# A change to a kernel

A Trainium2 kernel in Tile for eight cores. Each change is traced through the code before it is run; then its result is given, and at the end why.

## The inputs

From the reference program:

~~~python
D_MODEL = 2048
BATCH = 1
SEQ = 512
DEPTH = 2
CHUNK = 64
N_MEM = 256
N_A_LAYERS = DEPTH // 2
N_B_LAYERS = DEPTH - N_A_LAYERS
D_RNN = 3 * D_MODEL // 4
RNN_BLOCK = 128
N_RNN_BLOCKS = D_RNN // RNN_BLOCK
CONV_WIDTH = 4
LRU_C = 8.0
SB_HEAD_DIM = 128
D_SB = 3 * D_MODEL // 4
N_SB_HEADS = D_SB // SB_HEAD_DIM
N_MEM_HEADS = 4
MEM_HEAD_DIM = 128
D_MEM = N_MEM_HEADS * MEM_HEAD_DIM
D_MIX = D_RNN + D_MEM
Q_BLOCK = 128
EPS = 1e-6
kernel_name = "yoco_rglru_stickbreaking_memory_trunk"
_drawn_inputs = setup_float32
def setup_float32(seed: int = 0) -> dict:
    key = jax.random.key(0)
    ks = jax.random.split(key, 24)
    f32 = jnp.float32
    def normal(k, shape, scale):
        return jax.random.normal(k, shape, f32) * scale
    def gain(k, shape):
        return 1.0 + 0.02 * jax.random.normal(k, shape, f32)
    a_pow = jax.random.uniform(ks[13], (N_A_LAYERS, D_RNN), f32, 0.9, 0.999)
    s = a_pow ** (1.0 / LRU_C)
    lru_lambda = jnp.log(s) - jnp.log1p(-s)
    return {
        "x": normal(ks[0], (BATCH, SEQ, D_MODEL), 1.0),
        "mem": normal(ks[1], (BATCH, N_MEM, D_MODEL), 1.0),
        "mem_norm": gain(ks[2], (D_MODEL,)),
        "w_mem_kv": normal(ks[3], (DEPTH, D_MODEL, 2 * D_MEM), D_MODEL ** -0.5),
        "norm_a": gain(ks[4], (N_A_LAYERS, D_MODEL)),
        "w_in_a": normal(ks[5], (N_A_LAYERS, D_MODEL, 2 * D_RNN + 2 * D_MEM), D_MODEL ** -0.5),
        "conv_w": normal(ks[6], (N_A_LAYERS, CONV_WIDTH, D_RNN), CONV_WIDTH ** -0.5),
        "conv_b": normal(ks[7], (N_A_LAYERS, D_RNN), 0.01),
        "w_rec_gate": normal(ks[8], (N_A_LAYERS, N_RNN_BLOCKS, RNN_BLOCK, RNN_BLOCK), RNN_BLOCK ** -0.5),
        "b_rec_gate": normal(ks[9], (N_A_LAYERS, D_RNN), 0.01),
        "w_in_gate": normal(ks[10], (N_A_LAYERS, N_RNN_BLOCKS, RNN_BLOCK, RNN_BLOCK), RNN_BLOCK ** -0.5),
        "b_in_gate": normal(ks[11], (N_A_LAYERS, D_RNN), 0.01),
        "lru_lambda": lru_lambda,
        "w_out_a": normal(ks[12], (N_A_LAYERS, D_MIX, D_MODEL), D_MIX ** -0.5),
        "kv_norm": gain(ks[14], (D_MODEL,)),
        "w_kv": normal(ks[15], (D_MODEL, 2 * D_SB), D_MODEL ** -0.5),
        "norm_b": gain(ks[16], (N_B_LAYERS, D_MODEL)),
        "w_in_b": normal(ks[17], (N_B_LAYERS, D_MODEL, 2 * D_SB + 2 * D_MEM), D_MODEL ** -0.5),
        "w_out_b": normal(ks[18], (N_B_LAYERS, D_SB + D_MEM, D_MODEL), (D_SB + D_MEM) ** -0.5),
        "final_norm": gain(ks[19], (D_MODEL,)),
    }
def setup_float32(seed=0):
    import zlib
    import numpy as np
    out = dict(_drawn_inputs(seed))
    spreads = {}
    factors = {'mem_norm': 8.0,
     'norm_a': 6.601,
     'b_rec_gate': 8.0,
     'b_in_gate': 8.0,
     'kv_norm': 8.0,
     'norm_b': 8.0,
     'final_norm': 2.916}
    for name, (base, spread) in spreads.items():
        noise = np.random.default_rng([zlib.crc32(name.encode()), seed]).standard_normal(out[name].shape)
        drawn = base * np.exp(spread * noise) if base else spread * noise
        out[name] = __import__('jax').numpy.asarray(drawn.astype(out[name].dtype))
    for name, factor in factors.items():
        out[name] = (out[name] * factor).astype(out[name].dtype)
    return out
def setup_inputs():
    return {k: jnp.asarray(v).astype(jnp.bfloat16) for k, v in setup_float32(0).items()}
~~~

## The kernel

This version passes the check below.

~~~python
import ml_dtypes
import numpy as np
import concourse.bass as bass
import concourse.tile as tile
from concourse import mybir
BF = mybir.dt.bfloat16
F32 = mybir.dt.float32
H = mybir.dt.float16
ALU = mybir.AluOpType
AF = mybir.ActivationFunctionType
AX = mybir.AxisListType
D = 2048
EPS = 1e-6
SCALE = 128 ** -0.5
ALL8 = ("core_a", "core_b", "hbm")
CH = [(0, 256), (256, 256)]
GRP = [[0, 1], [2], [3]]
def input_shard_spec():
    return {
        "w_mem_kv": ("core_a", None, ("core_b", "hbm")),
        "w_out_a": (None, None, ALL8),
        "w_out_b": (None, None, ALL8),
        "final_norm": (ALL8,),
    }
def kernel(tc, ins, outs):
    nc = tc.nc
    with (
        tc.sbuf_pool(name="per", bufs=1) as per,
        tc.sbuf_pool(name="wk", bufs=2) as wk,
        tc.psum_pool(name="ps", bufs=2) as ps,
    ):
        E = mybir.EngineType
        with tc.manual_schedule(engines={E.PE, E.Activation, E.DVE, E.Pool, E.SP}):
            body(tc, nc, ins, outs[0], per, wk, ps)
def run(g):
    for _ in g:
        pass
def weave(main, bg):
    main, bg = iter(main), iter(bg)
    budget = 0
    done = False
    for w in main:
        budget -= w
        while budget <= 0 and not done:
            n = next(bg, None)
            if n is None:
                done = True
            else:
                budget += n
    if not done:
        run(bg)
def chain(*gs):
    for g in gs:
        yield from g
def body(tc, nc, ins, out, per, wk, ps):
    V, S, G, PE = nc.vector, nc.scalar, nc.gpsimd, nc.tensor
    def P(shape, dt, name):
        return per.tile(shape, dt, name=name)
    def acc(name):
        return ps.tile([128, 2, 256], F32, name=name, tag="acc", bufs=2)
    def misc(shape, dt, name):
        return ps.tile(shape, dt, name=name, tag="misc", bufs=2)
    def obank(name):
        return ps.tile([128, 2, 128], F32, name=name, tag="oo", bufs=2)
    def tp(shape, name, dt=H):
        return ps.tile(shape, dt, name=name, tag="tp", bufs=2)
    pid = nc.sync.partition_id()
    hi = pid // 6
    off_x = nc.sync.snap(pid * 256 + hi * 1536)
    off_g = nc.sync.snap(pid * 256 + hi * 512 + 1536)
    off_k = nc.sync.snap(pid % 6 * 256)
    off_v = nc.sync.snap(off_k + 1536)
    off_b = nc.sync.snap(pid % 6 * 2)
    off_d = nc.sync.snap(pid * 256)
    off_s = nc.sync.snap(pid * 128)
    par = PE.snap(PE.partition_id() % 2)
    eye = np.eye(128, dtype=np.float32)
    later = np.where(np.arange(128)[None, :] >= np.arange(128)[:, None], -1e20, 0.0)
    cbt = nc.inline_tensor(np.concatenate([eye, later], axis=1).astype(ml_dtypes.bfloat16), "cbt")
    sel = np.zeros((8, 128, 4), np.float32)
    for r in range(8):
        rec = 1.0 if r < 6 else 0.0
        sel[r, :, 0] = -rec / 16.0
        sel[r, :, 1] = (1.0 - rec) * 0.5
        sel[r, :, 2] = rec * -0.5
    selt = nc.inline_tensor(sel.reshape(1024, 4), "selt")
    consts = P([128, 256], BF, "consts")
    S.dma_start(out=consts[:], in_=cbt[:, :])
    ident, nmask = consts[:, 0:128], consts[:, 128:256]
    selc = P([128, 4], F32, "selc")
    def nat(name):
        return wk.tile([128, D], BF, name=name, tag="nat", bufs=4)
    def W(name):
        return P([128, 16, 256], BF, name)
    def kview(ap):
        return ap.rearrange("(k p) n -> p k n", p=128)
    last = []
    def load(dst, src):
        i = nc.sync.dma_start(out=dst, in_=src)
        if len(last) >= 4:
            tc.add_manual_dep(i.ins, last[-4].ins.name,
                              mybir.DependencyInfo(mybir.DependencyClass.Sync, mybir.DependencyReason.DATA),
                              reason="keep the DMA queues short")
        last.append(i)
    def load_w(w, view, step=4):
        for k in range(0, 16, step):
            load(w[:, k:k + step, :], view[:, k:k + step, :])
    def load_t(t, view):
        for j in range(2):
            load(t[:, 1024 * j:1024 * j + 1024], view[:, 1024 * j:1024 * j + 1024])
    xf, mf = ins["x"][0], ins["mem"][0]
    wmk = wk.tile([128, 16, 256], BF, name="wmk", tag="wmk", bufs=1)
    wax, wag, woa = W("wax"), W("wag"), W("woa")
    raw = {n: W(n) for n in ("wkk", "wkv", "wbq", "wbg")}
    wkk, wkv, wbq, wbg = (raw[n][:].bitcast(H) for n in ("wkk", "wkv", "wbq", "wbg"))
    xo = P([128, 4, 256], BF, "xo")
    wri = P([128, 2, 2, 128], BF, "wri")
    fg = P([128, 256], BF, "fg")
    pt = P([128, 128], BF, "pt")
    ptb = P([16, 128], BF, "ptb")
    V.memset(pt[:], 0.0)
    for i, n in enumerate(["norm_a", "mem_norm", "kv_norm", "norm_b"]):
        v = ins[n][0] if len(ins[n].shape) == 2 else ins[n][:]
        S.dma_start(out=pt[16 * i:16 * i + 16, :], in_=v.rearrange("(k p) -> k p", p=128))
    mt = [nat(f"mt{i}") for i in range(2)]
    xt = [nat(f"xt{i}") for i in range(2)]
    wmv = kview(ins["w_mem_kv"][0])
    wia = kview(ins["w_in_a"][0])
    load(mt[0][:, 0:1024], mf[0:128, 0:1024])
    load(mt[1][:, 0:1024], mf[128:256, 0:1024])
    load(mt[0][:, 1024:2048], mf[0:128, 1024:2048])
    load(mt[1][:, 1024:2048], mf[128:256, 1024:2048])
    load_w(wmk, wmv)
    for i in range(2):
        load_t(xt[i], xf[128 * i:128 * i + 128, :])
    row = 0
    for w in range(4):
        nc.sync.dma_start(out=ptb[row:row + 2, :],
                          in_=ins["conv_w"][0, w, bass.ds(off_k, 256)].rearrange("(u p) -> u p", u=2))
        row += 2
    for n in ["conv_b", "b_rec_gate", "b_in_gate", "lru_lambda"]:
        nc.sync.dma_start(out=ptb[row:row + 2, :],
                          in_=ins[n][0, bass.ds(off_k, 256)].rearrange("(u p) -> u p", u=2))
        row += 2
    load_w(wax, wia[:, :, bass.ds(off_x, 256)])
    nc.sync.dma_start(out=selc[:], in_=selt[bass.ds(off_s, 128), :])
    nc.sync.dma_start(out=wri[:, 0], in_=ins["w_rec_gate"][0, bass.ds(off_b, 2)].rearrange("u p n -> p u n"))
    nc.sync.dma_start(out=wri[:, 1], in_=ins["w_in_gate"][0, bass.ds(off_b, 2)].rearrange("u p n -> p u n"))
    load_w(wag, wia[:, :, bass.ds(off_g, 256)])
    for i in range(2, 4):
        xt.append(nat(f"xt{i}"))
        load_t(xt[i], xf[128 * i:128 * i + 128, :])
    kvv = kview(ins["w_kv"][:, :])
    wib = kview(ins["w_in_b"][0])
    load_w(raw["wkk"], kvv[:, :, bass.ds(off_k, 256)])
    load_w(woa, kview(ins["w_out_a"][0]))
    load(xo[:], xf[:, bass.ds(off_d, 256)].rearrange("(a p) n -> p a n", p=128))
    load_w(raw["wbq"], wib[:, :, bass.ds(off_x, 256)])
    load_w(raw["wkv"], kvv[:, :, bass.ds(off_v, 256)])
    load_w(raw["wbg"], wib[:, :, bass.ds(off_g, 256)])
    load(fg[:], ins["final_norm"][:].partition_broadcast(128))
    identh = P([128, 128], H, "identh")
    ident32 = P([128, 128], F32, "ident32")
    ones32 = P([128, 128], F32, "ones32")
    ones1 = P([128, 1], BF, "ones1")
    mhalf = P([128, 2], F32, "mhalf")
    V.memset(ones32[:], 1.0)
    V.memset(ones1[:], 1.0)
    V.memset(mhalf[:], -0.5)
    V.tensor_copy(out=ident32[:], in_=ident)
    V.tensor_copy(out=identh[:], in_=ident)
    GA, GM, GK, GB, CW, CB, BR, LAM = 0, 16, 32, 48, 64, 72, 74, 78
    prm_ps = tp([128, 64], "prm_ps", BF)
    PE.transpose(prm_ps[:], pt[0:64, :], ident[0:64, 0:64])
    prm = P([128, 128], F32, "prm")
    V.tensor_copy(out=prm[:, 0:64], in_=prm_ps[:])
    hb = P([128, 4], F32, "hb")
    lam = prm[:, LAM:LAM + 2]
    la1, la2, sp = P([128, 2], F32, "la1"), P([128, 2], F32, "la2"), P([128, 2], F32, "sp")
    c1, c2 = P([128, 2], F32, "c1"), P([128, 2], F32, "c2")
    cdg = P([128, 8, 128], BF, "cdg")
    def lru_params():
        t = tp([128, 16], "prm_ps2", BF)
        PE.transpose(t[:], ptb[:], ident[0:16, 0:16])
        V.tensor_copy(out=prm[:, 64:80], in_=t[:])
        S.activation(la1[:], lam, AF.Abs)
        S.activation(la2[:], la1[:], AF.Exp, scale=-1.0)
        S.activation(la1[:], la2[:], AF.Ln, bias=1.0)
        V.tensor_scalar(hb[:], prm[:, BR:BR + 4], 0.5, None, op0=ALU.mult)
        V.tensor_scalar(sp[:], lam, -1.0, 0.0, op0=ALU.mult, op1=ALU.max)
        for i in range(8):
            V.tensor_scalar(cdg[:, i, :], ident, prm[:, CW + i:CW + i + 1], None, op0=ALU.mult)
        V.tensor_add(sp[:], sp[:], la1[:])
        V.tensor_scalar(c1[:], sp[:], -8.0, None, op0=ALU.mult)
        V.tensor_scalar(c2[:], sp[:], -4.0, None, op0=ALU.mult)
    kvall = P([128, 8, 512], H, "kvall")
    yall = [P([128, 8, 2 * n], H, f"yall{c}") for c, (_, n) in enumerate(CH)]
    hall = [P([128, 8, 2 * n + 2 * (n // 128)], H, f"hall{c}") for c, (_, n) in enumerate(CH)]
    shared = [kvall] + yall + hall
    def half(t, g):
        f = t[:].rearrange("p r n -> p (r n)")
        w = t.shape[1] * t.shape[2] // 2
        return f[:, w * g:w * g + w].rearrange("p (r n) -> p r n", r=8)
    ydst = [yall[0][:], half(yall[1], 0), half(yall[1], 1)]
    fdst = [hall[0][:], half(hall[1], 0), half(hall[1], 1)]
    def split(dst, src):
        d = dst.rearrange("p (t s) -> p t s", s=2)
        V.tensor_scalar(d[:, :, 0], src, 1.0 / D, None, op0=ALU.mult)
        V.scalar_tensor_tensor(d[:, :, 1], src, 1.0 / D, d[:, :, 0], op0=ALU.mult, op1=ALU.subtract)
    def rstd_of(ssq, n, name, scale=1.0):
        ms = wk.tile([128, 2], F32, name=f"ms_{name}", tag="ms")
        rs = P([128, 2], F32, f"rs_{name}")
        V.tensor_scalar(ms[:, 0:n], ssq, scale, EPS, op0=ALU.mult, op1=ALU.add)
        G.tensor_tensor(rs[:, 0:n], ms[:, 0:n], mhalf[:, 0:n], op=ALU.pow)
        return rs
    def rows(rs, nt, name):
        dg = wk.tile([128, 2, 128], F32, name=f"dg{name}", tag="sq")
        rp = misc([128, 256], F32, f"rp{name}")
        for t in range(nt):
            V.tensor_scalar(dg[:, t, :], ident32[:], rs[:, t:t + 1], None, op0=ALU.mult)
            PE.matmul(rp[:, 128 * t:128 * t + 128], lhsT=ones32[:], rhs=dg[:, t, :], start=True, stop=True)
        R = wk.tile([128, 256], F32, name=f"R{name}", tag="R")
        S.activation(R[:, 0:128 * nt], rp[:, 0:128 * nt], AF.Copy)
        return R
    def sumsq(tiles, name):
        ssq = wk.tile([128, 2], F32, name=f"ssq_{name}", tag="ssq")
        d0 = wk.tile([128, D], BF, name=f"dump0_{name}", tag="tr")
        S.activation(d0[:], tiles[0][:], AF.Square, accum_out=ssq[:, 0:1])
        d1 = wk.tile([128, D], BF, name=f"dump1_{name}", tag="tr")
        V.scalar_tensor_tensor(d1[:], tiles[1][:], 1.0, tiles[1][:], op0=ALU.mult, op1=ALU.mult,
                               accum_out=ssq[:, 1:2])
        return rstd_of(ssq[:], 2, name, 1.0 / D)
    def transposes(tiles, gain, dst, name):
        for k0 in range(0, 16, 4):
            t = tp([128, 4, 256], f"tp_{name}{k0}", BF)
            for k in range(4):
                for i in range(2):
                    PE.transpose(t[:, k, 128 * i:128 * i + 128],
                                 tiles[i][:, 128 * (k0 + k):128 * (k0 + k) + 128], ident)
                yield 1
            for k in range(4):
                gcol = prm[:, gain + k0 + k:gain + k0 + k + 1]
                if k0 % 8:
                    S.activation(dst[:, k0 + k, :], t[:, k, :], AF.Copy, scale=gcol)
                else:
                    V.tensor_scalar(dst[:, k0 + k, :], t[:, k, :], gcol, None, op0=ALU.mult)
    def proj(a, w, src, n):
        for u in range(2):
            for k in range(16):
                PE.matmul(a[:, u, 0:n], lhsT=w[:, k, 128 * u:128 * u + 128], rhs=src(k),
                          start=(k == 0), stop=(k == 15))
                yield 1
    def mem_attend(qs, layer, name, res):
        sc = []
        for u in range(2):
            s = misc([128, 2, 256], F32, f"ms_{name}{u}")
            for t in range(2):
                PE.matmul(s[:, t, :], lhsT=qs[u][:, 128 * t:128 * t + 128],
                          rhs=kvall[:, bass.ds(par + 4 * layer, 1), 256 * u:256 * u + 256].rearrange("p a n -> p (a n)"),
                          start=True, stop=True)
            sc.append(s)
        yield 4
        ps_ = []
        for u in range(2):
            mx = wk.tile([128, 2], F32, name=f"mx_{name}{u}", tag="mx")
            V.tensor_reduce(mx[:], sc[u][:], axis=AX.X, op=ALU.max)
            V.tensor_scalar(mx[:], mx[:], -SCALE, None, op0=ALU.mult)
            p = wk.tile([128, 2, 256], H, name=f"p_{name}{u}", tag="p")
            l = wk.tile([128, 2], F32, name=f"l_{name}{u}", tag="l")
            for t in range(2):
                S.activation(p[:, t, :], sc[u][:, t, :], AF.Exp, bias=mx[:, t:t + 1], scale=SCALE,
                             accum_out=l[:, t:t + 1])
            ps_.append((p, l))
        yield 12
        for u in range(2):
            p, l = ps_[u]
            V.reciprocal(l[:], l[:])
            for t in range(2):
                V.tensor_scalar(p[:, t, :], p[:, t, :], l[:, t:t + 1], None, op0=ALU.mult)
        yield 6
        for u in range(2):
            p, l = ps_[u]
            pT = tp([128, 2, 256], f"pT_{name}{u}")
            for t in range(2):
                for m in range(2):
                    PE.transpose(pT[:, m, 128 * t:128 * t + 128], p[:, t, 128 * m:128 * m + 128], identh)
            pTs = wk.tile([128, 2, 256], H, name=f"pTs_{name}{u}", tag="pTs")
            V.tensor_copy(out=pTs[:], in_=pT[:])
            res.append(pTs)
        yield 8
    with tc.collective(
        replica_groups=[list(range(8))], shared_outs=[t[:] for t in shared], sems=5 + 2 * len(GRP)
    ) as cc:
        free = list(cc.sems)
        def gather(dst, src):
            s = free.pop(0)
            inc = cc.remote_dma_broadcast_einops(dst, src, remote_sem=s, repeat="R p f -> S p R f")
            return lambda: cc.wait_inc(s, inc, acquire=[dst])
        mT = wk.tile([128, 16, 256], H, name="mT", tag="uT")
        run(transposes(mt, GM, mT, "m"))
        rm = rows(sumsq(mt, "m"), 2, "m")
        am = acc("am")
        run(proj(am, wmk, lambda k: mT[:, k, :], 256))
        kvo = P([128, 512], H, "kvo")
        for u in range(2):
            V.tensor_mul(kvo[:, 256 * u:256 * u + 256], am[:, u, :], rm[:])
        wob = wk.tile([128, 16, 256], BF, name="wob", tag="wmk", bufs=1)
        load_w(wob, kview(ins["w_out_b"][0]))
        got_kv = gather(kvall[:], kvo[:])
        vms = P([128, 2, 2, 2, 128], H, "vms")
        def mem_values(layer):
            t = tp([128, 2, 2, 128], f"vt{layer}")
            for u in range(2):
                for m in range(2):
                    PE.transpose(t[:, u, m, :],
                                 kvall[:, bass.ds(par + 4 * layer + 2, 1), 256 * u + 128 * m:256 * u + 128 * m + 128]
                                 .rearrange("p a n -> p (a n)"), identh)
            V.tensor_scalar(vms[:, layer], t[:], selc[:, 1:2], None, op0=ALU.mult)
        xh = P([128, 2, 3 + 512], H, "xh")
        V.memset(xh[:, :, 0:3], 0.0)
        hprev = [None, None]
        ctx = [dict() for _ in CH]
        def a_in(c):
            t0, n = CH[c]
            d = ctx[c]
            uT = wk.tile([128, 16, 256], H, name=f"uT{c}", tag="uT")
            yield from transposes(xt[2 * c:2 * c + 2], GA, uT, f"x{c}")
            R = d["R"] = rows(sumsq(xt[2 * c:2 * c + 2], f"x{c}"), 2, f"x{c}")
            ax = acc(f"ax{c}")
            yield from proj(ax, wax, lambda k: uT[:, k, :], n)
            for u in range(2):
                V.tensor_mul(xh[:, u, 3 + t0:3 + t0 + n], ax[:, u, :], R[:])
            ag = acc(f"ag{c}")
            yield from proj(ag, wag, lambda k: uT[:, k, :], n)
            gr = wk.tile([128, 2, 256], F32, name=f"gra{c}", tag="gr")
            for u in range(2):
                V.tensor_mul(gr[:, u, :], ag[:, u, :], R[:])
            d["gr"] = gr
        def a_chain(c):
            t0, n = CH[c]
            d = ctx[c]
            xc = wk.tile([128, 2, 256], H, name=f"xc{c}", tag="xc")
            for u in range(2):
                cv = misc([128, 256], F32, f"cv{c}{u}")
                for w in range(4):
                    PE.matmul(cv[:], lhsT=cdg[:, 2 * w + u, :], rhs=xh[:, u, t0 + w:t0 + w + n],
                              start=(w == 0), stop=(w == 3))
                V.tensor_scalar(xc[:, u, :], cv[:], prm[:, CB + u:CB + u + 1], None, op0=ALU.add)
            yield 8
            tr = wk.tile([128, 2, 2, 256], F32, name=f"tr{c}", tag="tr")
            for u in range(2):
                gt = misc([128, 2, 256], F32, f"gt{c}{u}")
                for q in range(2):
                    PE.matmul(gt[:, q, :], lhsT=wri[:, q, u, :], rhs=xc[:, u, :], start=True, stop=True)
                for q in range(2):
                    S.activation(tr[:, q, u, :], gt[:, q, :], AF.Tanh, bias=hb[:, 2 * q + u:2 * q + u + 1], scale=0.5)
            yield 8
            aa = wk.tile([128, 2, 256], F32, name=f"aa{c}", tag="aa")
            a2 = wk.tile([128, 2, 256], F32, name=f"a2{c}", tag="a2")
            th = wk.tile([128, 2, 256], F32, name=f"th{c}", tag="th")
            for u in range(2):
                S.activation(aa[:, u, :], tr[:, 0, u, :], AF.Exp, bias=c2[:, u:u + 1], scale=c2[:, u:u + 1])
                S.activation(th[:, u, :], tr[:, 0, u, :], AF.Tanh, bias=c2[:, u:u + 1], scale=c2[:, u:u + 1])
            ix = tr[:, 1]
            V.scalar_tensor_tensor(ix, tr[:, 1], 1.0, xc[:], op0=ALU.add, op1=ALU.mult)
            V.tensor_mul(a2[:], aa[:], aa[:])
            V.scalar_tensor_tensor(a2[:], a2[:], 1.0, th[:], op0=ALU.add, op1=ALU.mult)
            yield 6
            if c == 0:
                got_kv()
                mem_values(0)
            pTs = []
            yield from mem_attend([xh[:, u, 3 + t0:3 + t0 + n] for u in range(2)], 0, f"a{c}", pTs)
            gr = d["gr"]
            tg = wk.tile([128, 2, 256], F32, name=f"tg{c}", tag="tg")
            S.activation(tg[:], gr[:], AF.Tanh, scale=0.5)
            V.scalar_tensor_tensor(tg[:], tg[:], 1.0, gr[:], op0=ALU.add, op1=ALU.mult)
            S.activation(a2[:], a2[:], AF.Sqrt, scale=selc[:, 0:1])
            V.tensor_mul(ix, ix, a2[:])
            hh = P([128, 2, 256], F32, f"hh{c}")
            for u in range(2):
                init = 0.0 if c == 0 else hprev[u]
                V.tensor_tensor_scan(hh[:, u, :], aa[:, u, :], tr[:, 1, u, :], init, op0=ALU.mult, op1=ALU.add)
                hprev[u] = hh[:, u, n - 1:n]
            yield 4
            yy = wk.tile([128, 2, 256], H, name=f"yy{c}", tag="yy")
            for u in range(2):
                om = misc([128, 256], F32, f"om{c}{u}")
                for m in range(2):
                    PE.matmul(om[:], lhsT=vms[:, 0, u, m, :], rhs=pTs[u][:, m, :], start=(m == 0), stop=(m == 1))
                V.tensor_add(th[:, u, :], om[:], hh[:, u, :])
            V.tensor_mul(yy[:], th[:], tg[:])
            d["got_y"] = gather(yall[c][:], yy[:].rearrange("p u n -> p (u n)"))
        hms = []
        def out_a(c):
            t0, n = CH[c]
            nt = n // 128
            ctx[c]["got_y"]()
            ah = acc(f"ah{c}")
            for j in range(2):
                for t in range(nt):
                    PE.matmul(ah[:, j, 128 * t:128 * t + 128], lhsT=xo[:, t0 // 128 + t, 128 * j:128 * j + 128],
                              rhs=ident, start=(t == 0), stop=False)
                for k in range(16):
                    r, u = k // 2, k % 2
                    PE.matmul(ah[:, j, :], lhsT=woa[:, k, 128 * j:128 * j + 128],
                              rhs=yall[c][:, r, n * u:n * u + n], start=False, stop=(k == 15))
                    yield 1
            hm = P([128, 2 * n + 2 * nt], H, f"hm{c}")
            sq = wk.tile([128, 2, 256], BF, name=f"sq{c}", tag="sq")
            S.activation(sq[:], ah[:], AF.Square)
            V.tensor_copy(out=hm[:, 0:2 * n], in_=ah[:].rearrange("p u n -> p (u n)"))
            pss = misc([128, 2], F32, f"pss{c}")
            for t in range(nt):
                for j in range(2):
                    PE.matmul(pss[:, t:t + 1], lhsT=sq[:, j, 128 * t:128 * t + 128], rhs=ones1[:],
                              start=(j == 0), stop=(j == 1))
            split(hm[:, 2 * n:], pss[:, 0:nt])
            ctx[c]["got_h"] = gather(hall[c][:], hm[:])
            hms.append(hm)
        kT = P([128, 2, 512], H, "kT")
        vv = [P([128, 256], H, f"vv{j}") for j in range(4)]
        def fold(n, w, col, eng, ks=range(16)):
            for k in ks:
                eng.tensor_scalar(w[:, k, :], raw[n][:, k, :], prm[:, col + k:col + k + 1], None, op0=ALU.mult)
        def hk(c):
            n = CH[c][1]
            return lambda k: hall[c][:, k // 2, n * (k % 2):n * (k % 2) + n]
        def b_rows(c):
            n = CH[c][1]
            d = ctx[c]
            ss = wk.tile([128, 2], F32, name=f"ss{c}", tag="ss")
            V.tensor_reduce(ss[:], hall[c][:, :, 2 * n:].rearrange("p r (t s) -> p t r s", s=2), axis=AX.XY, op=ALU.add)
            rs = rstd_of(ss[:], 2, f"b{c}")
            d["R"] = rows(rs, 2, f"b{c}")
            vsc = wk.tile([128, 2], F32, name=f"vsc{c}", tag="vsc")
            V.tensor_scalar(vsc[:], rs[:], selc[:, 2:3], None, op0=ALU.mult)
            d["vsc"] = vsc
        def b_qk(c, first=None):
            t0, n = CH[c]
            d = ctx[c]
            ak = acc(f"ak{c}")
            yield from proj(ak, wkk, hk(c), n)
            if first:
                first()
            for u in range(2):
                V.tensor_mul(kT[:, u, t0:t0 + n], ak[:, u, :], d["R"][:])
            qT = d["qT"] = wk.tile([128, 2, 256], H, name=f"qT{c}", tag="qT")
            aq = acc(f"aq{c}")
            yield from proj(aq, wbq, hk(c), n)
            for u in range(2):
                V.tensor_mul(qT[:, u, :], aq[:, u, :], d["R"][:])
        def b_vg(c):
            t0, n = CH[c]
            d = ctx[c]
            av = acc(f"av{c}")
            for t in range(n // 128):
                for k in range(16):
                    PE.matmul(av[:, t, :], lhsT=hk(c)(k)[:, 128 * t:128 * t + 128], rhs=wkv[:, k, :],
                              start=(k == 0), stop=(k == 15))
                    yield 1
                S.activation(vv[t0 // 128 + t][:], av[:, t, :], AF.Copy, scale=d["vsc"][:, t:t + 1])
            ag = acc(f"bg{c}")
            yield from proj(ag, wbg, hk(c), n)
            gr = wk.tile([128, 2, 256], F32, name=f"gr{c}", tag="gr")
            for u in range(2):
                V.tensor_mul(gr[:, u, :], ag[:, u, :], d["R"][:])
            tg = wk.tile([128, 2, 256], F32, name=f"tgb{c}", tag="tg")
            S.activation(tg[:], gr[:], AF.Tanh, scale=0.5)
            V.scalar_tensor_tensor(gr[:], tg[:], 1.0, gr[:], op0=ALU.add, op1=ALU.mult)
            d["gr"] = gr
        def stick_z(c, t, u):
            d = ctx[c]
            i = CH[c][0] // 128 + t
            nk = 128 * (i + 1)
            z = misc([128, 512], F32, f"z{c}{u}{t}")
            PE.matmul(z[:, 0:nk], lhsT=d["qT"][:, u, 128 * t:128 * t + 128], rhs=kT[:, u, 0:nk], start=True, stop=False)
            PE.matmul(z[:, nk - 128:nk], lhsT=ident, rhs=nmask, start=False, stop=True)
            kp = wk.tile([128, 512], F32, name=f"kp{c}{u}{t}", tag="a2")
            S.activation(kp[:, 0:nk], z[:, 0:nk], AF.Sigmoid, scale=-SCALE)
            return kp
        def stick_w(c, t, u, kp):
            i = CH[c][0] // 128 + t
            nk = 128 * (i + 1)
            sc = wk.tile([128, 513], F32, name=f"sc{c}{u}{t}", tag="th")
            V.memset(sc[:, nk:nk + 1], 1.0)
            V.tensor_tensor_scan(sc[:, nk - 1::-1], kp[:, nk - 1::-1], kp[:, nk - 1::-1], 1.0,
                                 op0=ALU.mult, op1=ALU.min)
            wq = wk.tile([128, 512], H, name=f"wq{c}{u}{t}", tag="sq")
            V.scalar_tensor_tensor(wq[:, 0:nk], kp[:, 0:nk], 1.0, sc[:, 1:nk + 1], op0=ALU.subtract, op1=ALU.mult)
            return wq
        def stick_t(c, t, u, wq):
            i = CH[c][0] // 128 + t
            wt = tp([128, 4, 128], f"wt{c}{u}{t}")
            for j in range(i + 1):
                PE.transpose(wt[:, j, :], wq[:, 128 * j:128 * j + 128], identh)
            ws = wk.tile([128, 4, 128], H, name=f"ws{c}{u}{t}", tag="xc")
            S.activation(ws[:, 0:i + 1, :], wt[:, 0:i + 1, :], AF.Copy)
            return ws
        def stick_pv(c, t, u, ws, pTs):
            d = ctx[c]
            i = CH[c][0] // 128 + t
            if u == 0:
                d[f"oo{t}"] = obank(f"oo{c}{t}")
            oo = d[f"oo{t}"]
            for m in range(2):
                PE.matmul(oo[:, u, :], lhsT=vms[:, 1, u, m, :], rhs=pTs[u][:, m, 128 * t:128 * t + 128],
                          start=(m == 0), stop=False)
            for j in range(i + 1):
                PE.matmul(oo[:, u, :], lhsT=vv[j][:, 128 * u:128 * u + 128], rhs=ws[:, j, :],
                          start=False, stop=(j == i))
        sent = []
        def send_y(c, t, yy, off, last_t):
            d = ctx[c]
            if c == 1:
                yy, off = wk.tile([128, 2, 128], H, name=f"yb{t + 2}", tag="yyt"), 0
            V.tensor_mul(yy[:, :, off:off + 128], d[f"oo{t}"][:], d["gr"][:, :, 128 * t:128 * t + 128])
            if last_t:
                g = len(sent)
                sent.append(gather(ydst[g], yy[:].rearrange("p u n -> p (u n)")))
        def b_chain(c, wait_v):
            pTs = []
            d = ctx[c]
            items = [(t, u) for t in range(2) for u in range(2)]
            yield from mem_attend([d["qT"][:, u, :] for u in range(2)], 1, f"b{c}", pTs)
            kp = {0: stick_z(c, *items[0])}
            yield 4
            yy = wk.tile([128, 2, 256], H, name="yb0", tag="yy") if c == 0 else None
            for i, (t, u) in enumerate(items):
                if i + 1 < 4:
                    kp[i + 1] = stick_z(c, *items[i + 1])
                wq = stick_w(c, t, u, kp[i])
                yield 8 + 2 * c
                if i == 3:
                    send_y(c, 0, yy, 0, c == 1)
                ws = stick_t(c, t, u, wq)
                yield 4
                stick_pv(c, t, u, ws, pTs)
            send_y(c, 1, yy, 128, True)
        def out_b(g):
            sent[g]()
            ts = GRP[g]
            nt = len(ts)
            n = 128 * nt
            src = ydst[g]
            ab = acc(f"ab{g}")
            fm = P([128, 258 * nt], H, f"fm{g}")
            sf = wk.tile([128, 2], F32, name=f"sfl{g}", tag="l")
            for a, t in enumerate(ts):
                c = t // 2
                off = 128 * (t % 2)
                for j in range(2):
                    PE.matmul(ab[:, a, 128 * j:128 * j + 128], lhsT=hms[c][:, 256 * j + off:256 * j + off + 128],
                              rhs=ident, start=(j == 0), stop=False)
                for k in range(16):
                    r, u = k // 2, k % 2
                    PE.matmul(ab[:, a, :], lhsT=src[:, r, n * u + 128 * a:n * u + 128 * a + 128], rhs=wob[:, k, :],
                              start=False, stop=(k == 15))
                    yield 1
                sq = wk.tile([128, 256], BF, name=f"sqf{g}{t}", tag="sqf")
                S.activation(sq[:], ab[:, a, :], AF.Square, accum_out=sf[:, a:a + 1])
                V.tensor_mul(fm[:, 256 * a:256 * a + 256], ab[:, a, :], fg[:])
            split(fm[:, 256 * nt:], sf[:, 0:nt])
            ctx[0][f"got_f{g}"] = gather(fdst[g], fm[:])
        def final(g):
            ctx[0][f"got_f{g}"]()
            ts = GRP[g]
            nt = len(ts)
            hc = fdst[g]
            ss = wk.tile([128, 2], F32, name=f"sf{g}", tag="ss")
            V.tensor_reduce(ss[:, 0:nt], hc[:, :, 256 * nt:].rearrange("p r (t s) -> p t r s", s=2), axis=AX.XY, op=ALU.add)
            rs = rstd_of(ss[:, 0:nt], nt, f"f{g}")
            for a, t in enumerate(ts):
                ot = wk.tile([128, 8, 256], BF, name=f"ot{t}", tag="nat", bufs=4)
                for e in range(2):
                    o, i = ot[:, 4 * e:4 * e + 4, :], hc[:, 4 * e:4 * e + 4, 256 * a:256 * a + 256]
                    if e:
                        S.activation(o, i, AF.Copy, scale=rs[:, a:a + 1])
                    else:
                        V.tensor_scalar(o, i, rs[:, a:a + 1], None, op0=ALU.mult)
                    nc.sync.dma_start(out=out[0, 128 * t:128 * t + 128, 1024 * e:1024 * e + 1024],
                                      in_=o.rearrange("p r n -> p (r n)"))
        run(a_in(0))
        lru_params()
        weave(a_in(1), a_chain(0))
        def folds(n, w, col, engs):
            for k in range(16):
                fold(n, w, col, engs[k % len(engs)], [k])
        def a1_then():
            yield from a_chain(1)
        def folding(n, w, col, eng):
            for k in range(16):
                fold(n, w, col, eng, [k])
                yield 1
        folds("wkk", wkk, GK, [V])
        weave(out_a(0), a_chain(1))
        folds("wbq", wbq, GB, [G])
        mem_values(1)
        ctx[0]["got_h"]()
        def first0():
            b_rows(0)
        run(b_qk(0, first0))
        folds("wkv", wkv, GK, [V])
        run(out_a(1))
        folds("wbg", wbg, GB, [V, G])
        def wait_h1():
            ctx[1]["got_h"]()
            yield 0
        weave(chain(b_vg(0), wait_h1(), b_qk(1, lambda: b_rows(1))), b_chain(0, None))
        weave(chain(b_vg(1), out_b(0)), b_chain(1, None))
        final(0)
        for g in range(1, 3):
            run(out_b(g))
        for g in range(1, 3):
            final(g)
~~~

## The check

Each version is built for the chip and then run in the instruction-level simulator with its race detector on. The run must end, and the outputs must be finite and agree with the reference within bounds. A version can fail by a data race, a semaphore race, a deadlock, NaN or inf, wrong values, a read of memory that it has not written, or a refusal by the build. The simulator fills memory that was never written with NaN and refuses most reads of bytes that still belong to an earlier tile. Tile gives a tile its slot at its first write; tiles of one tag take their slots in the order in which the code first writes them, while other ready work may be reordered; a deadlock over slots is found when the kernel is built.

## Change 1, to the kernel above

~~~diff
--- before.py
+++ after.py
@@ -35,23 +35,43 @@
 def run(g):
     for _ in g:
         pass
-def weave(main, bg):
-    main, bg = iter(main), iter(bg)
-    budget = 0
-    done = False
-    for w in main:
-        budget -= w
-        while budget <= 0 and not done:
-            n = next(bg, None)
-            if n is None:
-                done = True
-            else:
-                budget += n
-    if not done:
-        run(bg)
-def chain(*gs):
-    for g in gs:
-        yield from g
+class Weaver:
+    def __init__(self):
+        self.bgs = []
+    def spawn(self, g):
+        self.bgs.append([g, 0])
+    def step(self, b):
+        if callable(b[1]):
+            assert b[1]()
+            b[1] = 0
+        n = next(b[0], None)
+        if n is None:
+            self.bgs.remove(b)
+            return False
+        b[1] = n if callable(n) else b[1] + n
+        return True
+    def tick(self, w):
+        for b in list(self.bgs):
+            if callable(b[1]):
+                if not b[1]():
+                    continue
+                b[1] = 0
+            b[1] -= w
+            while not callable(b[1]) and b[1] <= 0 and self.step(b):
+                pass
+    def join(self, g):
+        for b in list(self.bgs):
+            if b[0] is g:
+                while self.step(b):
+                    pass
+    def main(self, g):
+        for w in g:
+            self.tick(w)
+def hook(g, n, fn):
+    for i, w in enumerate(g):
+        yield w
+        if i + 1 == n:
+            fn()
 def body(tc, nc, ins, out, per, wk, ps):
     V, S, G, PE = nc.vector, nc.scalar, nc.gpsimd, nc.tensor
     def P(shape, dt, name):
@@ -73,6 +93,7 @@
     off_b = nc.sync.snap(pid % 6 * 2)
     off_d = nc.sync.snap(pid * 256)
     off_s = nc.sync.snap(pid * 128)
+    off_ks = S.snap(S.partition_id() % 6 * 256)
     par = PE.snap(PE.partition_id() % 2)
     eye = np.eye(128, dtype=np.float32)
     later = np.where(np.arange(128)[None, :] >= np.arange(128)[:, None], -1e20, 0.0)
@@ -122,6 +143,13 @@
     for i, n in enumerate(["norm_a", "mem_norm", "kv_norm", "norm_b"]):
         v = ins[n][0] if len(ins[n].shape) == 2 else ins[n][:]
         S.dma_start(out=pt[16 * i:16 * i + 16, :], in_=v.rearrange("(k p) -> k p", p=128))
+    S.dma_start(out=ptb[0:8, :].rearrange("(w u) p -> w u p", u=2),
+                in_=ins["conv_w"][0, :, bass.ds(off_ks, 256)].rearrange("w (u p) -> w u p", u=2))
+    row = 8
+    for n in ["conv_b", "b_rec_gate", "b_in_gate", "lru_lambda"]:
+        S.dma_start(out=ptb[row:row + 2, :],
+                    in_=ins[n][0, bass.ds(off_ks, 256)].rearrange("(u p) -> u p", u=2))
+        row += 2
     mt = [nat(f"mt{i}") for i in range(2)]
     xt = [nat(f"xt{i}") for i in range(2)]
     wmv = kview(ins["w_mem_kv"][0])
@@ -133,15 +161,6 @@
     load_w(wmk, wmv)
     for i in range(2):
         load_t(xt[i], xf[128 * i:128 * i + 128, :])
-    row = 0
-    for w in range(4):
-        nc.sync.dma_start(out=ptb[row:row + 2, :],
-                          in_=ins["conv_w"][0, w, bass.ds(off_k, 256)].rearrange("(u p) -> u p", u=2))
-        row += 2
-    for n in ["conv_b", "b_rec_gate", "b_in_gate", "lru_lambda"]:
-        nc.sync.dma_start(out=ptb[row:row + 2, :],
-                          in_=ins[n][0, bass.ds(off_k, 256)].rearrange("(u p) -> u p", u=2))
-        row += 2
     load_w(wax, wia[:, :, bass.ds(off_x, 256)])
     nc.sync.dma_start(out=selc[:], in_=selt[bass.ds(off_s, 128), :])
     nc.sync.dma_start(out=wri[:, 0], in_=ins["w_rec_gate"][0, bass.ds(off_b, 2)].rearrange("u p n -> p u n"))
@@ -224,15 +243,17 @@
         return R
     def sumsq(tiles, name):
         ssq = wk.tile([128, 2], F32, name=f"ssq_{name}", tag="ssq")
-        d0 = wk.tile([128, D], BF, name=f"dump0_{name}", tag="tr")
-        S.activation(d0[:], tiles[0][:], AF.Square, accum_out=ssq[:, 0:1])
-        d1 = wk.tile([128, D], BF, name=f"dump1_{name}", tag="tr")
-        V.scalar_tensor_tensor(d1[:], tiles[1][:], 1.0, tiles[1][:], op0=ALU.mult, op1=ALU.mult,
-                               accum_out=ssq[:, 1:2])
+        for i in range(2):
+            d0 = wk.tile([128, D], BF, name=f"dump{i}_{name}", tag="tr")
+            if i == 0 or name == "m":
+                S.activation(d0[:], tiles[i][:], AF.Square, accum_out=ssq[:, i:i + 1])
+            else:
+                V.scalar_tensor_tensor(d0[:], tiles[i][:], 1.0, tiles[i][:], op0=ALU.mult, op1=ALU.mult,
+                                       accum_out=ssq[:, i:i + 1])
         return rstd_of(ssq[:], 2, name, 1.0 / D)
     def transposes(tiles, gain, dst, name):
         for k0 in range(0, 16, 4):
-            t = tp([128, 4, 256], f"tp_{name}{k0}", BF)
+            t = ps.tile([128, 4, 256], BF, name=f"tp_{name}{k0}", tag="oo" if k0 % 8 else "tp", bufs=2)
             for k in range(4):
                 for i in range(2):
                     PE.transpose(t[:, k, 128 * i:128 * i + 128],
@@ -298,9 +319,23 @@
             return lambda: cc.wait_inc(s, inc, acquire=[dst])
         mT = wk.tile([128, 16, 256], H, name="mT", tag="uT")
         run(transposes(mt, GM, mT, "m"))
-        rm = rows(sumsq(mt, "m"), 2, "m")
+        uTs = [None, None]
+        Rs = {}
+        W_ = Weaver()
+        def x_in(c):
+            uTs[c] = wk.tile([128, 16, 256], H, name=f"uT{c}", tag="uT")
+            yield from transposes(xt[2 * c:2 * c + 2], GA, uTs[c], f"x{c}")
+        def setR(key, tiles):
+            rs = sumsq(tiles, key)
+            Rs[key] = lambda: rows(rs, 2, key)
+        setR("m", mt)
         am = acc("am")
-        run(proj(am, wmk, lambda k: mT[:, k, :], 256))
+        def late_rm():
+            Rs["m"] = Rs["m"]()
+        W_.spawn(x_in0 := x_in(0))
+        W_.main(hook(proj(am, wmk, lambda k: mT[:, k, :], 256), 24, late_rm))
+        W_.join(x_in0)
+        rm = Rs["m"]
         kvo = P([128, 512], H, "kvo")
         for u in range(2):
             V.tensor_mul(kvo[:, 256 * u:256 * u + 256], am[:, u, :], rm[:])
@@ -320,22 +355,23 @@
         V.memset(xh[:, :, 0:3], 0.0)
         hprev = [None, None]
         ctx = [dict() for _ in CH]
-        def a_in(c):
-            t0, n = CH[c]
-            d = ctx[c]
-            uT = wk.tile([128, 16, 256], H, name=f"uT{c}", tag="uT")
-            yield from transposes(xt[2 * c:2 * c + 2], GA, uT, f"x{c}")
-            R = d["R"] = rows(sumsq(xt[2 * c:2 * c + 2], f"x{c}"), 2, f"x{c}")
+        def a_x(c):
+            t0, n = CH[c]
             ax = acc(f"ax{c}")
-            yield from proj(ax, wax, lambda k: uT[:, k, :], n)
-            for u in range(2):
-                V.tensor_mul(xh[:, u, 3 + t0:3 + t0 + n], ax[:, u, :], R[:])
+            def late():
+                ctx[c]["R"] = Rs[f"x{c}"]()
+            yield from hook(proj(ax, wax, lambda k: uTs[c][:, k, :], n), 24, late)
+            for u in range(2):
+                V.tensor_mul(xh[:, u, 3 + t0:3 + t0 + n], ax[:, u, :], ctx[c]["R"][:])
+        def a_g(c):
+            t0, n = CH[c]
+            d = ctx[c]
             ag = acc(f"ag{c}")
-            yield from proj(ag, wag, lambda k: uT[:, k, :], n)
+            yield from proj(ag, wag, lambda k: uTs[c][:, k, :], n)
             gr = wk.tile([128, 2, 256], F32, name=f"gra{c}", tag="gr")
             for u in range(2):
-                V.tensor_mul(gr[:, u, :], ag[:, u, :], R[:])
-            d["gr"] = gr
+                V.tensor_mul(gr[:, u, :], ag[:, u, :], d["R"][:])
+            d["gr"] = d["gra"] = gr
         def a_chain(c):
             t0, n = CH[c]
             d = ctx[c]
@@ -370,6 +406,7 @@
                 got_kv()
                 mem_values(0)
             pTs = []
+            yield lambda: "gr" in d
             yield from mem_attend([xh[:, u, 3 + t0:3 + t0 + n] for u in range(2)], 0, f"a{c}", pTs)
             gr = d["gr"]
             tg = wk.tile([128, 2, 256], F32, name=f"tg{c}", tag="tg")
@@ -383,6 +420,7 @@
                 V.tensor_tensor_scan(hh[:, u, :], aa[:, u, :], tr[:, 1, u, :], init, op0=ALU.mult, op1=ALU.add)
                 hprev[u] = hh[:, u, n - 1:n]
             yield 4
+            d["yy"] = True
             yy = wk.tile([128, 2, 256], H, name=f"yy{c}", tag="yy")
             for u in range(2):
                 om = misc([128, 256], F32, f"om{c}{u}")
@@ -395,7 +433,6 @@
         def out_a(c):
             t0, n = CH[c]
             nt = n // 128
-            ctx[c]["got_y"]()
             ah = acc(f"ah{c}")
             for j in range(2):
                 for t in range(nt):
@@ -436,21 +473,22 @@
             vsc = wk.tile([128, 2], F32, name=f"vsc{c}", tag="vsc")
             V.tensor_scalar(vsc[:], rs[:], selc[:, 2:3], None, op0=ALU.mult)
             d["vsc"] = vsc
-        def b_qk(c, first=None):
+        def b_k(c):
             t0, n = CH[c]
             d = ctx[c]
             ak = acc(f"ak{c}")
-            yield from proj(ak, wkk, hk(c), n)
-            if first:
-                first()
+            yield from hook(proj(ak, wkk, hk(c), n), 20, lambda: b_rows(c))
             for u in range(2):
                 V.tensor_mul(kT[:, u, t0:t0 + n], ak[:, u, :], d["R"][:])
+        def b_q(c):
+            t0, n = CH[c]
+            d = ctx[c]
             qT = d["qT"] = wk.tile([128, 2, 256], H, name=f"qT{c}", tag="qT")
             aq = acc(f"aq{c}")
             yield from proj(aq, wbq, hk(c), n)
             for u in range(2):
                 V.tensor_mul(qT[:, u, :], aq[:, u, :], d["R"][:])
-        def b_vg(c):
+        def b_v(c):
             t0, n = CH[c]
             d = ctx[c]
             av = acc(f"av{c}")
@@ -460,6 +498,10 @@
                               start=(k == 0), stop=(k == 15))
                     yield 1
                 S.activation(vv[t0 // 128 + t][:], av[:, t, :], AF.Copy, scale=d["vsc"][:, t:t + 1])
+            d["v"] = True
+        def b_g(c):
+            t0, n = CH[c]
+            d = ctx[c]
             ag = acc(f"bg{c}")
             yield from proj(ag, wbg, hk(c), n)
             gr = wk.tile([128, 2, 256], F32, name=f"gr{c}", tag="gr")
@@ -532,9 +574,12 @@
                 wq = stick_w(c, t, u, kp[i])
                 yield 8 + 2 * c
                 if i == 3:
+                    yield lambda: d["gr"] is not d["gra"]
                     send_y(c, 0, yy, 0, c == 1)
                 ws = stick_t(c, t, u, wq)
                 yield 4
+                if i == 0:
+                    yield lambda: "v" in d
                 stick_pv(c, t, u, ws, pTs)
             send_y(c, 1, yy, 128, True)
         def out_b(g):
@@ -580,34 +625,56 @@
                         V.tensor_scalar(o, i, rs[:, a:a + 1], None, op0=ALU.mult)
                     nc.sync.dma_start(out=out[0, 128 * t:128 * t + 128, 1024 * e:1024 * e + 1024],
                                       in_=o.rearrange("p r n -> p (r n)"))
-        run(a_in(0))
+        def do(fn):
+            fn()
+            yield 0
+        def folding(n, w, col, eng, ks, step):
+            for k in ks:
+                fold(n, w, col, eng, [k])
+                yield step
         lru_params()
-        weave(a_in(1), a_chain(0))
-        def folds(n, w, col, engs):
-            for k in range(16):
-                fold(n, w, col, engs[k % len(engs)], [k])
-        def a1_then():
-            yield from a_chain(1)
-        def folding(n, w, col, eng):
-            for k in range(16):
-                fold(n, w, col, eng, [k])
-                yield 1
-        folds("wkk", wkk, GK, [V])
-        weave(out_a(0), a_chain(1))
-        folds("wbq", wbq, GB, [G])
+        setR("x0", xt[0:2])
+        W_.main(a_x(0))
+        A0, A1 = a_chain(0), a_chain(1)
+        W_.spawn(A0)
+        W_.main(a_g(0))
+        W_.main(x_in(1))
+        setR("x1", xt[2:4])
+        W_.main(a_x(1))
+        W_.spawn(A1)
+        fK = folding("wkk", wkk, GK, V, range(16), 2)
+        W_.spawn(fK)
+        W_.main(a_g(1))
+        W_.join(A0)
+        ctx[0]["got_y"]()
+        run(folding("wbq", wbq, GB, G, range(8), 0))
+        W_.main(out_a(0))
+        W_.join(A1)
+        W_.join(fK)
         mem_values(1)
         ctx[0]["got_h"]()
-        def first0():
-            b_rows(0)
-        run(b_qk(0, first0))
-        folds("wkv", wkv, GK, [V])
-        run(out_a(1))
-        folds("wbg", wbg, GB, [V, G])
-        def wait_h1():
-            ctx[1]["got_h"]()
-            yield 0
-        weave(chain(b_vg(0), wait_h1(), b_qk(1, lambda: b_rows(1))), b_chain(0, None))
-        weave(chain(b_vg(1), out_b(0)), b_chain(1, None))
+        W_.main(b_k(0))
+        run(folding("wbq", wbq, GB, V, range(8, 16), 0))
+        W_.main(b_q(0))
+        B0, B1 = b_chain(0, None), b_chain(1, None)
+        W_.spawn(B0)
+        ctx[1]["got_y"]()
+        fV = folding("wkv", wkv, GK, V, range(16), 2)
+        W_.spawn(fV)
+        W_.main(out_a(1))
+        W_.join(fV)
+        run(folding("wbg", wbg, GB, G, range(16), 0))
+        W_.main(b_v(0))
+        W_.main(b_g(0))
+        ctx[1]["got_h"]()
+        W_.main(b_k(1))
+        W_.main(b_q(1))
+        W_.join(B0)
+        W_.spawn(B1)
+        W_.main(b_v(1))
+        W_.main(out_b(0))
+        W_.main(b_g(1))
+        W_.join(B1)
         final(0)
         for g in range(1, 3):
             run(out_b(g))
~~~

### Trace

1. The hunks in order.
 - `Weaver` and `hook` replace `weave` and `chain`. They set emission order only.
 - `off_ks` is a new register value on the Activation queue.
 - `ptb` loads move from SP to Activation. The four conv_w loads become one with a split destination.
 - `sumsq` puts both squares of "m" on ScalarE (tag `tr`).
 - `transposes` alternates tags `tp` and `oo`.
 - `rows` is deferred through `setR`, and x_in(0) is woven into the `am` projection.
 - `a_in` becomes x_in, a_x, a_g; `b_qk` and `b_vg` become b_k, b_q, b_v, b_g.
 - Callable yields guard `gr` and `v`.
 - `got_y` moves out of `out_a`, and the driver is rewritten.

2. `ptb`, first write. Destination `ptb[0:8, :].rearrange("(w u) p -> w u p", u=2)` has w stepping 2 rows (count 4), u stepping 1 row (count 2), p 128. Element (w,u,p) names row 2w+u, which is the old order: w=0 gives rows 0,1; w=2 gives 4,5; w=3 gives 6,7. Rows 8 to 15 follow from `row = 8`. All 16 rows are named before `PE.transpose(t[:], ptb[:], ...)`.
 Does the split address correctly? The Trainium skill's DMA page warns that an SBUF-side pattern whose later dim steps whole partitions builds and runs but mis-addresses on the chip, since the partition comes from dim 0 alone. Here u is such a dim. Rows 1,3,5,7 would then stay unwritten, and u=1 data would land 256 bytes along partitions 0,2,4,6. By flat indexing the pattern is right. The split is an even run of 8 rows, but the source (steps 1536, 128, 1) cannot fold w and u. Whether the builder splits the copy by row, or the simulator indexes flat, is not printed. This remains the open risk.

3. PSUM space: `acc`, `misc`, `oo`, `tp` have 2 slots each, 8 banks. A [128,4,256] BF tile is 2048 bytes, exactly one bank, so it fits `oo`. For k0=0,4,8,12 the tags are tp, oo, tp, oo. Each tile is evacuated after its four yields, and `obank` first appears in B0, long after. No slot is held.

4. `uT`, 2 slots: mT, uT0, uT1. uT0 is written while mT is still read, in the second slot. uT1 is written in x_in(1), after `am` has consumed mT. Closed.

5. Tag `tr`, 2 slots, 4096 bytes for both kinds. Order: dump0_m, dump1_m, dump0_x0, dump1_x0, tr0, dump0_x1, dump1_x1, tr1. While tr0 lives, can two dumps pass? dump0_x1 takes the other slot and has no reader, so dump1_x1 follows it there, then tr1. No cycle.

6. Tag `misc` is the place for a slot deadlock: `mem_attend` holds two score tiles across `yield 4`, and a main-side `rp` or `pss` emitted inside that window would wait on reads queued behind it. Ticks by hand:
 - A0 in a_g(0): steps at ticks 1, 8, 16, 22, then waits on `"gr" in d`.
 - x_in(1): tick 1 writes scores, tick 4 reads them, tick 16 normalises.
 - a_x(1): tick 6 transposes, tick 14 scan, tick 18 sends y0. The hook emits `rows` after tick 24. Outside the window.
 - A1: cv, gt, aa at ticks 1, 8, 16 of a_g(1). In out_a(0), scores at tick 1, read at 4; `pss` comes after 32. Outside.
 - B0: scores at tick 1 of out_a(1), read at 4; `pss` after 32. Outside.
 - B1: scores at tick 1 of b_v(1), read at 4; b_v(1) has no `misc`.
 Stick tiles `z` are read by ScalarE in the same step.

7. The callables. B0 reaches the `"v"` guard at tick 14 of b_v(0); `d["v"] = True` comes at its end, so `stick_pv` reads written `vv`. At i=3 the guard `d["gr"] is not d["gra"]` is met at tick 32 of b_g(0) and passes on tick 1 of b_k(1). Then sent[0] is emitted at tick 4 there, before out_b(0) calls `sent[0]()`. B1 meets its `gr` guard at tick 22 of b_g(1), and `join(B1)` asserts it after b_g(1) has ended. A0 is already gone at its join; A1 is joined with 2 ticks left.

8. Other tags. `R`: Rm, Rx0, Rx1, Rb0, Rb1, each reusing one already consumed. `gr`: gra0, gra1, gr0, gr1; gra0 ends in A0 before b_g(0). `l`: B1's pair ends at tick 22 of b_v(1), and `sfl0` is first written after 16 ticks of out_b(0). `oo`: oo00 and oo01 end in send_y before oo10. `a2`: kp0 ends in stick_w(0) before kp2. Nothing waits in a ring.

9. Remote reuse. f0 overwrites hall[0] on peers. Its sender waited for sent[0] of every core; that y used gr0, made by b_g(0), the last PE reader of hall[0], and the Trainium skill states matmuls complete in program order. f1 and f2 overwrite hall[1] after sent[1] and sent[2], which need gr1 from b_g(1). y of B0 overwrites yall[0] after every core's h0, which follows its out_a(0). Moving b_g(1) behind out_b(0) keeps this, because the guard forces send_y onto the new `gr`.

10. Semaphores: kv, y0, h0, y1, h1, three y, three f make 11 = 5 + 2·3. The pop order is the same on every core, and each wait follows its own send in emission. No new shared increment appears.

11. Folds before use: fK is joined before b_k(0). wbq 0–7 go on GpSimd, 8–15 on VectorE before b_q(0), disjoint slices. fV is joined before b_v(0), and wbg is folded before b_g(0). `prm` 64–80 is written by `lru_params` before `cdg`, `hb` and A0; x_in(0) needs only columns 0–15, written earlier. xt2 and xt3 wait for mt slots, whose readers need only earlier loads.

12. Weighing. Slots, guards, remote reuse and semaphore counts close by hand. The riskiest new access is the split `ptb` destination of step 2: its flat indices name the right rows 0–7, which is the line that closes it if the simulator indexes flat, while the skill's chip warning would make it a read of unwritten rows. No other fault is met, so a narrow pass is the forecast.

Verdict before the run: it passes the check (chance of passing: 56 in 100).

### Result

The version read memory that it had not written, or went out of bounds.

~~~text
concourse.bass_interp.WorkerFailure: Worker process crashed during simulation: 1 (exit code 1), 2 (exit code 1), 3 (exit code 1), 4 (exit code 1), 5 (exit code 1), 6 (exit code 1), 7 (exit code 1), 8 (exit code 1)
Worker 1 raised ValueError: ptb_126: access pattern [[256, 4], [1, 256]] at element offset 0, with 2-byte elements, spans bytes [0, 512) of each partition, counted from the tensor's first byte there, but the tensor's bytes there are [0, 256). On trn2 a run past the end does not wrap into the next partition: it lands on whatever is allocated after the tensor in the same one. Keep the access inside the tensor, or allocate one tensor that covers the whole range
(The other workers' errors are in this exception's `raised`, and on stderr.)
~~~

## Trying a fix

Step 2 found this fault. In the message, `[256, 4]` is w's two-row step and `[1, 256]` is u folded with p; 256 two-byte elements span 512 bytes, where a `ptb` row has 256. A repair must keep rows on dim 0; one copy per w does.

~~~diff
--- before.py
+++ after.py
@@ -144,6 +144,7 @@
         v = ins[n][0] if len(ins[n].shape) == 2 else ins[n][:]
         S.dma_start(out=pt[16 * i:16 * i + 16, :], in_=v.rearrange("(k p) -> k p", p=128))
-    S.dma_start(out=ptb[0:8, :].rearrange("(w u) p -> w u p", u=2),
-                in_=ins["conv_w"][0, :, bass.ds(off_ks, 256)].rearrange("w (u p) -> w u p", u=2))
+    for w in range(4):
+        S.dma_start(out=ptb[2 * w:2 * w + 2, :],
+                    in_=ins["conv_w"][0, w, bass.ds(off_ks, 256)].rearrange("(u p) -> u p", u=2))
     row = 8
     for n in ["conv_b", "b_rec_gate", "b_in_gate", "lru_lambda"]:
~~~

Each of the four copies names two whole rows through dim 0, so rows 0 to 7 are filled in the old order and no run passes 256 bytes. The loads stay on the Activation queue with `off_ks`. The patch adds three copies and no tile. The remaining risk is a fault in the rewritten driver that the early stop hid, such as an ordering of remote writes; steps 6 to 10 hold on a recount, so a pass is more likely. Chance of passing: 80 in 100.

The patched version passed the check.

The run confirms that four two-row copies fill `ptb` within bounds and that the other hunks, left in, pass together; the patched version was not run on a chip. It cures the fault and gives up only the merging of the conv_w loads, which stay on the Activation queue. No hunk was tested alone. The forecast's "steps 6 to 10 hold on a recount" is false for step 8: B1's `l` pair is last read at tick 16, not 22.

## Why change 1 failed

The partition of an SBUF operand in a DMA comes from dim 0 alone, and later steps run on inside that partition's row. The message states the second half, and the Trainium skill's DMA page states both. Before the change each copy named two rows with u as dim 0. A chip would be harmed: the page gives the effect as measured on trn2, and rows 1, 3, 5 and 7 would not be loaded before `PE.transpose(t[:], ptb[:], ...)`.

The trace in hindsight. Step 2 found the place, cited the right rule and even derived the unwritten odd rows, then left it open: "Whether the builder splits the copy by row, or the simulator indexes flat, is not printed." Step 12 went on to let flat indexing close it. The skill page already decided the matter: such a pattern builds and mis-addresses. No printed line splits the copy. Sizing one partition against its row would have shown the overrun before the run.

Step 2's "256 bytes along partitions 0,2,4,6" is right when counted from the first byte of `ptb` there. The tensor ends at that point, and the step did not say that the access leaves it.

Step 6 says ticks of x_in(1) carry A0's scores; A0 first waits on `yield lambda: "gr" in d`, which a_g(0) satisfies at its end, so that holds. Step 8 has a harmless slip: B1's `l` pair is last read in the normalising step, at tick 16 of b_v(1), not at tick 22.

The trace named no second fault, and the run showed none. The patched version keeps the other hunks; that run supports them in the simulator.

To carry over. When the SBUF side of a DMA, source or destination, is a rearranged view, as after a merge of several copies, check that only dim 0 of the view steps partitions and that all later dims stay inside one partition's row of the tile.
